# A change to a kernel

A Trainium2 kernel in raw Bass for eight cores. Each change is traced through the code before it is run; then its result is given, and at the end why.

## The reference

~~~python
import jax, jax.numpy as jnp
from jax import lax
import numpy as np
D_MODEL = 1024
BATCH = 8
SEQ = 8192
DEPTH = 1
DEC_BATCH = 32
DEC_SEQ = 2048
PAST_LEN = 128
MIX_WIDTH = D_MODEL
W_A = MIX_WIDTH // 2
W_B = MIX_WIDTH - W_A
HEAD_DIM = 64
N_HEADS_A = W_A // HEAD_DIM
N_HEADS_B = W_B // HEAD_DIM
CONV_A = 3
CONV_B = 31
RMS_EPS = 1e-6
LN_EPS = 1e-5
IN_COLS = 4 * W_A + 3 * W_B
SPLITS = (W_A, 2 * W_A, 3 * W_A, 4 * W_A, 4 * W_A + W_B, 4 * W_A + 2 * W_B)
kernel_name = "hybrid_gated_conv_conformer_encoder"
def rmsnorm(x, g):
    xf = x.astype(jnp.float32)
    y = xf * lax.rsqrt(jnp.mean(xf * xf, axis=-1, keepdims=True) + RMS_EPS)
    return (y * g.astype(jnp.float32)).astype(x.dtype)
def dwconv(x, w):
    k = w.shape[0]
    pad = k // 2
    return lax.conv_general_dilated(
        x, w[:, None, :].astype(x.dtype), window_strides=(1,), padding=[(pad, pad)],
        dimension_numbers=("NWC", "WIO", "NWC"), feature_group_count=x.shape[-1])
def head_layernorm(x, g, b):
    bsz, L, _ = x.shape
    xf = x.astype(jnp.float32).reshape(bsz, L, N_HEADS_B, HEAD_DIM)
    mu = jnp.mean(xf, axis=-1, keepdims=True)
    var = jnp.mean(jnp.square(xf - mu), axis=-1, keepdims=True)
    y = ((xf - mu) * lax.rsqrt(var + LN_EPS)).reshape(bsz, L, W_B)
    return (y * g.astype(jnp.float32) + b.astype(jnp.float32)).astype(x.dtype)
def mixer_layer(x, c, norm_g, w_ada, b_ada, w_in, conv_a_w, conv_b_w, conv_b_b, ln_g, ln_b, w_out):
    mod = jax.nn.silu(c) @ w_ada + b_ada
    shift, scale, gate = jnp.split(mod, 3, axis=-1)
    h = rmsnorm(x, norm_g) * (1.0 + scale[:, None, :]) + shift[:, None, :]
    p = h @ w_in
    a_in, a_b, a_c, a_z, b_v, b_g, b_z = jnp.split(p, SPLITS, axis=-1)
    y_a = a_b * dwconv(a_c * a_in, conv_a_w) * jax.nn.silu(a_z)
    u = b_v * jax.nn.sigmoid(b_g)
    u = dwconv(u, conv_b_w) + conv_b_b
    y_b = jax.nn.silu(head_layernorm(u, ln_g, ln_b)) * jax.nn.silu(b_z)
    y = jnp.concatenate([y_a, y_b], axis=-1) @ w_out
    return x + gate[:, None, :] * y
def run_trunk(x, c, norm_g, w_ada, b_ada, w_in, conv_a_w, conv_b_w, conv_b_b, ln_g, ln_b, w_out, final_g):
    for l in range(DEPTH):
        x = mixer_layer(x, c, norm_g[l], w_ada[l], b_ada[l], w_in[l], conv_a_w[l],
                        conv_b_w[l], conv_b_b[l], ln_g[l], ln_b[l], w_out[l])
    return rmsnorm(x, final_g)
def setup_inputs(seed: int = 0) -> dict:
    key = jax.random.key(seed)
    ks = jax.random.split(key, 16)
    f32 = jnp.float32
    D = D_MODEL
    x_prompt = jax.random.normal(ks[0], (BATCH, SEQ, D), f32)
    x_sample = jax.random.normal(ks[1], (DEC_BATCH, DEC_SEQ, D), f32)
    c_prompt = jax.random.normal(ks[2], (BATCH, D), f32)
    c_sample = jax.random.normal(ks[3], (DEC_BATCH, D), f32)
    norm_g = 1.0 + 0.02 * jax.random.normal(ks[4], (DEPTH, D), f32)
    w_ada = jax.random.normal(ks[5], (DEPTH, D, 3 * D), f32) * (D ** -0.5)
    b_ada = 0.02 * jax.random.normal(ks[6], (DEPTH, 3 * D), f32)
    w_in = jax.random.normal(ks[7], (DEPTH, D, IN_COLS), f32) * (D ** -0.5)
    conv_a_w = jax.random.normal(ks[8], (DEPTH, CONV_A, W_A), f32) * (CONV_A ** -0.5)
    conv_b_w = jax.random.normal(ks[9], (DEPTH, CONV_B, W_B), f32) * (CONV_B ** -0.5)
    conv_b_b = 0.02 * jax.random.normal(ks[10], (DEPTH, W_B), f32)
    ln_g = 1.0 + 0.02 * jax.random.normal(ks[11], (DEPTH, W_B), f32)
    ln_b = 0.02 * jax.random.normal(ks[12], (DEPTH, W_B), f32)
    w_out = jax.random.normal(ks[13], (DEPTH, MIX_WIDTH, D), f32) * (MIX_WIDTH ** -0.5)
    final_g = 1.0 + 0.02 * jax.random.normal(ks[14], (D,), f32)
    return {"x_prompt": x_prompt, "x_sample": x_sample, "c_prompt": c_prompt, "c_sample": c_sample,
            "norm_g": norm_g, "w_ada": w_ada, "b_ada": b_ada, "w_in": w_in,
            "conv_a_w": conv_a_w, "conv_b_w": conv_b_w, "conv_b_b": conv_b_b,
            "ln_g": ln_g, "ln_b": ln_b, "w_out": w_out, "final_g": final_g}
def reference(x_prompt, x_sample, c_prompt, c_sample, norm_g, w_ada, b_ada, w_in,
              conv_a_w, conv_b_w, conv_b_b, ln_g, ln_b, w_out, final_g):
    y_prompt = run_trunk(x_prompt, c_prompt, norm_g, w_ada, b_ada, w_in, conv_a_w,
                         conv_b_w, conv_b_b, ln_g, ln_b, w_out, final_g)
    y_sample = run_trunk(x_sample, c_sample, norm_g, w_ada, b_ada, w_in, conv_a_w,
                         conv_b_w, conv_b_b, ln_g, ln_b, w_out, final_g)
    return (y_prompt, y_sample)
~~~

## The kernel

This version passes the check below. Parts that the changes do not touch are left out, as marked.

~~~python
import contextlib
import numpy as np
import concourse.bass as bass
import concourse.mybir as mybir
from concourse.bass_utils import run_bass_kernel_spmd
F32 = mybir.dt.float32
BF16 = mybir.dt.bfloat16
AF = mybir.ActivationFunctionType
ALU = mybir.AluOpType
D = 1024
NT = 512
WA_ = 512
# ... lines 13 to 19 left out
PH = 8
MT = 1024
SH = 5
class Tracker:
# ... lines 24 to 39 left out
    def _sem(self, key):
        if key not in self.sems:
            self.nsem += 1
            self.sems[key] = self.stack.enter_context(self.nc.semaphore("sm%d" % self.nsem))
            self.count[key] = 0
        return self.sems[key]
    def _need(self, eng, evs):
        need = {}
        for ev in evs:
            if ev is None:
                continue
            k, v = ev
            if v > need.get(k, 0):
                need[k] = v
        for k, v in need.items():
            if self.waited[eng].get(k, 0) >= v:
                continue
            self.waited[eng][k] = v
            sem = self.sems[k]
            self.streams[eng].append(lambda e, sem=sem, v=v: e.wait_ge(sem, v))
    def _deps(self, eng, reads, writes):
        evs = []
        for b in reads:
            evs.append(self.lastw.get(b))
        for b in writes:
            evs.append(self.lastw.get(b))
# ... lines 66 to 73 left out
    def op(self, eng, fn, reads=(), writes=(), signal=True):
        self._touch(reads, writes)
        self._need(eng, self._deps(eng, reads, writes))
        self.pending[eng].append((tuple(reads), tuple(writes)))
        if signal:
            self.count[eng] += 1
            v = self.count[eng]
            sem = self.sems[eng]
            self.streams[eng].append(lambda e, fn=fn, sem=sem: fn(e).then_inc(sem, 1))
            ev = (eng, v)
            for rs, ws in self.pending[eng]:
                for b in rs:
                    self.readers.setdefault(b, []).append(ev)
                for b in ws:
                    self.lastw[b] = ev
                    self.readers[b] = []
            self.pending[eng] = []
        else:
            self.streams[eng].append(lambda e, fn=fn: fn(e))
    def dma(self, eng, fn, reads=(), writes=(), semkey=None):
        self._touch(reads, writes)
        self._sem(semkey)
        self._need(eng, self._deps(eng, reads, writes))
        self.count[semkey] += 16
        v = self.count[semkey]
        sem = self.sems[semkey]
        self.streams[eng].append(lambda e, fn=fn, sem=sem: fn(e).then_inc(sem, 16))
        ev = (semkey, v)
        for b in reads:
            self.readers.setdefault(b, []).append(ev)
        for b in writes:
            self.lastw[b] = ev
            self.readers[b] = []
        return ev
# ... lines 108 to 117 left out
class Ring:
# ... lines 119 to 121 left out
    def next(self, pin=False):
# ... lines 123 to 126 left out
        if pin:
            self.pinned.add(j)
        return self.bufs[j], (self.name, j)
    def unpin(self, key):
        self.pinned.discard(key[1])
def build_nc(seq_tiles=SEQ_TILES):
    nseq = len(seq_tiles)
    ntiles = sum(seq_tiles)
    nmac = ntiles // 2
    mac_seq, mac_first, mac_last, mac_halo = [], [], [], []
    nb = 0
    for s, n in enumerate(seq_tiles):
        for t in range(n // 2):
            mac_seq.append(s)
            mac_first.append(t == 0)
            mac_last.append(t == n // 2 - 1)
            if t == n // 2 - 1:
                mac_halo.append(None)
            else:
                mac_halo.append(nb)
                nb += 1
    HC = 16 * nb
    nc = bass.Bass("TRN2", target_bir_lowering=False)
    x_d = nc.dram_tensor("x", [ntiles * NT, D], F32, kind="ExternalInput").ap()
    cT_d = nc.dram_tensor("cT", [D, nseq], F32, kind="ExternalInput").ap()
    ng_d = nc.dram_tensor("ngT", [128, 8], F32, kind="ExternalInput").ap()
    wada_d = nc.dram_tensor("w_ada", [D, 3 * D], F32, kind="ExternalInput").ap()
    badaT_d = nc.dram_tensor("b_adaT", [128, 24], F32, kind="ExternalInput").ap()
    bgate_d = nc.dram_tensor("b_gate", [nseq, D], F32, kind="ExternalInput").ap()
    win_d = nc.dram_tensor("w_in", [D, INC], F32, kind="ExternalInput").ap()
# ... lines 157 to 161 left out
    wout_d = nc.dram_tensor("w_out", [D, D], F32, kind="ExternalInput").ap()
    fg_d = nc.dram_tensor("fg", [1, D], F32, kind="ExternalInput").ap()
    y_d = nc.dram_tensor("y", [ntiles * NT, D], F32, kind="ExternalOutput").ap()
    gate_d = nc.dram_tensor("gate_scratch", [nseq, D], F32).ap()
    u_d = nc.dram_tensor("u_scratch", [2, 512, PH, 128], BF16).ap()
    uh_d = nc.dram_tensor("uh_scratch", [512, PH, 2 * max(nb, 1)], BF16).ap()
# ... lines 168 to 170 left out
    with contextlib.ExitStack() as st:
# ... lines 172 to 177 left out
        w_out_sb = sb("w_out_sb", [128, 8, D], BF16)
        WC = Ring("wc", [sb("wc%d" % i, [128, 4 * SH * 128], BF16) for i in range(2)], T)
        V = sb("V", [128, 32, 132], BF16)
        VH = sb("VH", [128, 32, 2 * max(nb, 1)], BF16)
# ... lines 182 to 184 left out
        t1H = sb("t1H", [128, 4, max(nb, 1)], BF16)
        ga = sb("ga", [128, 4, PH, 128], BF16)
        gb = sb("gb", [128, 4, PH, 128], BF16)
        XN = Ring("xn", [sb("xn%d" % i, [128, PH, 128], BF16) for i in range(2)], T)
        BR = Ring("br", [sb("br%d" % i, [128, PH, 128], BF16) for i in range(2)], T)
# ... lines 190 to 203 left out
        fg_bc = sb("fg_bc", [128, D], F32)
        gate_bc = sb("gate_bc", [128, D], F32)
        xs = sb("xs", [128, 4, D + 2], BF16)
# ... lines 207 to 212 left out
        XB = Ring("xb", [sb("xb%d" % i, [128, D + 1], F32) for i in range(6)], T)
# ... lines 214 to 223 left out
        def small_load(t, d, key):
            T.dma("sync", lambda e: e.dma_start(out=t[:], in_=d), writes=[key], semkey=("ld", key))
        small_load(cT_sb, cT_d.rearrange("(k p) s -> p k s", p=128), "cT")
        identf, ifkey = TP.next(pin=True)
# ... lines 228 to 230 left out
        for xb in XB.bufs:
            T.op("vector", lambda e, xb=xb: e.memset(xb[:, D:D + 1], float(np.sqrt(RMS_EPS * D))), writes=["xeps"])
# ... lines 233 to 240 left out
        def load_w(blk, kh, after=()):
            c = slice(blk * NT, (blk + 1) * NT)
            k0 = kh * 4
            T.dma("gpsimd", lambda e: e.dma_start(out=w_in_sb[:, k0:k0 + 4, c],
                                                  in_=win_d[k0 * 128:(k0 + 4) * 128, c].rearrange("(k p) c -> p k c", p=128)),
                  reads=list(after), writes=[("w_in", blk, kh)], semkey=("wl", blk, kh))
        wo_st = {}
        def wo_load(n):
            kc, c = divmod(n, 4)
            w, wkey = wo_st[n] = WS.next(pin=True)
            T.dma("sync", lambda e: e.dma_start(out=w[:], in_=wout_d[kc * 128:(kc + 1) * 128, c * 256:(c + 1) * 256]),
                  writes=[wkey], semkey=("ws", wkey[1]))
        def wo_mul(n, eng="gpsimd"):
            kc, c = divmod(n, 4)
            w, wkey = wo_st.pop(n)
            T.op(eng, lambda e: e.tensor_tensor(out=w_out_sb[:, kc, c * 256:(c + 1) * 256], in0=w[:], in1=gate_bc[:, c * 256:(c + 1) * 256], op=ALU.mult),
                 reads=[wkey, "gate_bc"], writes=[("w_out", kc, c)])
            WS.unpin(wkey)
        def wo_step(n):
            wo_mul(n)
            if n + 3 < 32:
                wo_load(n + 3)
        a_bufs = {}
        def a_load(i, subs=range(4), after=()):
            m, q = divmod(i, 2)
            for sub in subs:
                xbuf, xkey = XB.next(pin=True)
                T.dma("sync", lambda e, xbuf=xbuf, r=4 * q + sub: e.dma_start(out=xbuf[:, 0:D], in_=x_v[m, r]),
                      reads=list(after), writes=[xkey], semkey=("xl", xkey[1]))
                a_bufs[sub] = (xbuf, xkey)
# ... lines 271 to 278 left out
        def a_scale(xbuf, xkey, dst, dkey, c, np_=128, eng="scalar"):
            if eng == "scalar":
                T.op("scalar", lambda e: e.activation(out=dst[0:np_], in_=xbuf[0:np_, 0:D], func=AF.Copy, scale=rsA[0:np_, c:c + 1]),
                     reads=[xkey, ("rsA", c)], writes=[dkey])
            else:
                T.op("gpsimd", lambda e: e.tensor_scalar(out=dst[0:np_], in0=xbuf[0:np_, 0:D], scalar1=rsA[0:np_, c:c + 1], scalar2=1.0,
                                                         op0=ALU.mult, op1=ALU.mult),
                     reads=[xkey, ("rsA", c)], writes=[dkey])
            XB.unpin(xkey)
# ... lines 288 to 290 left out
        def xbar(i, sub):
            hT = hTb[i % 2]
            T.dma("sync", lambda e: e.dma_start_transpose(out=hT[:, :, sub * 128:(sub + 1) * 128], in_=xs[:, sub, 0:D]),
                  reads=[("xs", sub)], writes=[("hTs", i % 2, sub)], semkey=("xt", i % 2, sub))
        def h_mod(i, kc, eng="scalar"):
            hT, s = hTb[i % 2], mac_seq[i // 2]
            r, w = [("hTs", i % 2, sub) for sub in range(4)] + ["gsT", "shT"], [("hT", i % 2, kc)]
            if eng == "scalar":
                T.op("scalar", lambda e: e.activation(out=hT[:, kc, :], in_=hT[:, kc, :], func=AF.Identity, scale=gsT[:, kc, s:s + 1],
                                                      bias=shT[:, kc, s:s + 1]), reads=r, writes=w)
            else:
                T.op("vector", lambda e: e.tensor_scalar(out=hT[:, kc, :], in0=hT[:, kc, :], scalar1=gsT[:, kc, s:s + 1],
                                                         scalar2=shT[:, kc, s:s + 1], op0=ALU.mult, op1=ALU.add), reads=r, writes=w)
        def turn_tile(i):
            hT, s = hTb[i % 2], mac_seq[i // 2]
            for kc in range(8):
                pb, pkey = PB.next()
                pt = pb[:].bitcast(BF16)
                for sub in range(4):
                    pe_transpose(xs[:, sub, kc * 128:(kc + 1) * 128], ("xs", sub), 128, pt, pkey, sub * 128, sub == 3)
                T.op("vector", lambda e, pt=pt, kc=kc: e.tensor_scalar(out=hT[:, kc, :], in0=pt[:, 0:NT], scalar1=gsT[:, kc, s:s + 1],
                                                                       scalar2=shT[:, kc, s:s + 1], op0=ALU.mult, op1=ALU.add),
                     reads=[pkey, "gsT", "shT"], writes=[("hT", i % 2, kc)])
        def mod_load(kc, third, pin=False):
            xbuf, xkey = XB.next(pin=pin)
            T.dma("sync", lambda e: e.dma_start(out=xbuf[:, 0:D], in_=wada_d[kc * 128:(kc + 1) * 128, third * D:(third + 1) * D]),
                  writes=[xkey], semkey=("xl", xkey[1]))
            return xbuf, xkey
        a_load(0)
        for sub in range(4):
            xbuf, xkey = a_bufs[sub]
            c = a_square(xbuf, [xkey], xs[:, sub, 0:D + 1], ("xs", sub))
            a_scale(xbuf, xkey, xs[:, sub, 0:D], ("xs", sub), c, eng="gpsimd")
        order = [(blk, kh) for blk in (5, 4, 0, 2, 3, 1, 6) for kh in range(2)]
        mbank, mbkey = PB.next(pin=True)
        for kc in range(8):
            for third in (1, 0):
                xbuf, xkey = mod_load(kc, third)
                for h in range(2):
                    q = (1 - third) * 2 + h
                    T.op("tensor", lambda e, xbuf=xbuf, kc=kc, h=h, q=q: e.matmul(
                        mbank[32 * q:32 * q + 32, :], lhsT=scT[:, kc, :], rhs=xbuf[:, h * NT:(h + 1) * NT],
                        start=(kc == 0), stop=(kc == 7), tile_position=(0, 32 * q)),
                        reads=["scT", xkey], writes=[mbkey], signal=(h == 1))
                if (kc, third) == (5, 1):
                    for n, (blk, kh) in enumerate(order):
                        load_w(blk, kh, after=[xkey] if n == 0 else [])
# ... lines 338 to 343 left out
            if kc >= 4:
                for k2 in (2 * kc - 8, 2 * kc - 7):
                    pb, pkey = PB.next()
                    pt = pb[:].bitcast(BF16)
                    for sub in range(4):
                        pe_transpose(xs[:, sub, k2 * 128:(k2 + 1) * 128], ("xs", sub), 128, pt, pkey, sub * 128, sub == 3)
                    T.op("scalar", lambda e, pt=pt, k2=k2: e.activation(out=hTb[0][:, k2, :], in_=pt[:, 0:NT], func=AF.Copy),
                         reads=[pkey], writes=[("hT", 0, k2)])
        mbuf, mkey = TP.next(pin=True)
        T.op("vector", lambda e: e.tensor_copy(out=mbuf[:], in_=mbank[:]), reads=[mbkey], writes=[mkey])
        PB.unpin(mbkey)
# ... lines 355 to 359 left out
        for third, dst, dkey in ((1, gsT, "gsT"), (0, shT, "shT")):
            bias = badaT[:, third * 8:third * 8 + 8].rearrange("p (h b) -> p h b", h=2).unsqueeze(3).to_broadcast([128, 2, 4, nseq])
            T.op("vector", lambda e, third=third, dst=dst, bias=bias: e.tensor_tensor(
                out=dst[:].rearrange("p (h b) s -> p h b s", h=2), in0=mt5[:, 1 - third, :, :, 0:nseq], in1=bias, op=ALU.add),
                reads=[mtkey, "badaT"], writes=[dkey])
            if third == 1:
                T.op("vector", lambda e: e.tensor_tensor(out=gsT[:], in0=gsT[:], in1=ngT[:].unsqueeze(2).to_broadcast([128, 8, nseq]), op=ALU.mult),
                     reads=["gsT", "ngT"], writes=["gsT"])
        TP.unpin(mkey)
        TP.unpin(ifkey)
        for kc in range(8):
# ... lines 371 to 375 left out
        a_load(1, after=[("w_in", 5, 1)])
        T.dma("sync", lambda e: e.dma_start(out=wtap, in_=wt_d), writes=gbkeys, semkey=("ld", "wtap"))
# ... lines 378 to 381 left out
        def halo_load():
            for c0 in range(0, nb, 8):
                xbuf, xkey = XB.next(pin=True)
                nrow = 16 * min(8, nb - c0)
                xn, xnkey = XN.next(pin=True)
                bs = [(m, b) for m, b in enumerate(mac_halo) if b is not None and c0 <= b < c0 + 8]
                for m, b in bs:
                    T.dma("sync", lambda e, xbuf=xbuf, b=b, c0=c0, m=m: e.dma_start(
                        out=xbuf[16 * (b - c0):16 * (b - c0) + 16, 0:D], in_=x_d[(m + 1) * MT:(m + 1) * MT + 16, :]),
                        writes=[(xkey, b)] + ([xkey] if b == c0 else []), semkey=("hl", b))
                hal.append((c0, nrow, xbuf, xkey, xn[:].rearrange("p r c -> p (r c)"), xnkey, [xkey] + [(xkey, b) for m, b in bs]))
        def halo_scale():
            for c0, nrow, xbuf, xkey, xnf, xnkey, keys in hal:
                jb, jkey = TP.next()
                c = a_square(xbuf, keys, TPT[jkey[1]][:].bitcast(BF16)[:, 0:D + 1], jkey, nrow)
                a_scale(xbuf, xkey, xnf, xnkey, c, np_=nrow)
        def halo_turn():
            for k2 in range(8):
                pb, pkey = PB.next()
                pt = pb[:].bitcast(BF16)
                for n, (c0, nrow, xbuf, xkey, xnf, xnkey, keys) in enumerate(hal):
                    pe_transpose(xnf[0:nrow, k2 * 128:(k2 + 1) * 128], xnkey, nrow, pt, pkey, 16 * c0, n == len(hal) - 1)
                T.op("scalar", lambda e, pt=pt, k2=k2: e.activation(out=hTh(k2), in_=pt[:, 0:HC], func=AF.Copy),
                     reads=[pkey], writes=[("hh", k2)] + Vkeys)
            for c0, nrow, xbuf, xkey, xnf, xnkey, keys in hal:
                XN.unpin(xnkey)
            segs = {}
            for m, b in enumerate(mac_halo):
                if b is not None:
                    lo, hi = segs.get(mac_seq[m], (16 * b, 16 * b))
                    segs[mac_seq[m]] = (min(lo, 16 * b), max(hi, 16 * b + 16))
            hkeys = [("hh", kc) for kc in range(8)]
            for mt_, op in ((gsT, ALU.mult), (shT, ALU.add)):
                for s, (lo, hi) in segs.items():
                    hv = t1[:, :, 1, 0:3, :].rearrange("p j r n -> p j (r n)").rearrange("p j (k c) -> p j k c", k=2)[:, :, :, lo:hi]
                    T.op("gpsimd", lambda e, mt_=mt_, op=op, s=s, lo=lo, hi=hi, hv=hv: e.tensor_tensor(
                        out=hv, in0=hv, in1=mt_[:, :, s:s + 1].rearrange("p (j k) s -> p j k s", j=4).to_broadcast([128, 4, 2, hi - lo]), op=op),
# ... lines 419 to 428 stand in the diff
            T.dma("sync", lambda e: e.dma_start(out=wc_d[h], in_=w), reads=keys, writes=[("wcd", h)], semkey=("wcs", h))
        wc_slot = {}
        def wc_load(h):
            w, wkey = WC.next(pin=True)
            T.dma("sync", lambda e: e.dma_start(out=w[:], in_=wc_d[h]), reads=[("wcd", h)], writes=[wkey], semkey=("wcl", wkey[1]))
            wc_slot[h] = (w, wkey)
        gate_st = {}
        def gate_load(kc):
            gate_st[kc] = mod_load(kc, 2, pin=True)
        def gate_piece(kc):
            if kc == 0:
                gate_st["bank"] = PB.next(pin=True)
                gate_st["bias"] = TP.next(pin=True)
                bb, bk = gate_st["bias"]
                for q in range(4):
                    T.dma("sync", lambda e, q=q: e.dma_start(out=bb[32 * q:32 * q + nseq, 0:256], in_=bgate_d[:, q * 256:(q + 1) * 256]),
                          writes=[(bk, q)] + ([bk] if q == 0 else []), semkey=("gb", q))
            bank, bkey = gate_st["bank"]
            xbuf, xkey = gate_st[kc]
            for q in range(4):
                T.op("tensor", lambda e, q=q: e.matmul(
                    bank[32 * q:32 * q + 32, 0:256], lhsT=scT[:, kc, :], rhs=xbuf[:, q * 256:(q + 1) * 256],
                    start=(kc == 0), stop=(kc == 7), tile_position=(0, 32 * q)),
                    reads=["scT", xkey], writes=[bkey], signal=(q == 3))
            XB.unpin(xkey)
            if kc == 7:
                bb, bk = gate_st["bias"]
                for q in range(4):
# ... lines 457 to 459 left out
                    T.dma("sync", lambda e, q=q: e.dma_start(out=gate_d[:, q * 256:(q + 1) * 256], in_=bb[32 * q:32 * q + nseq, 0:256]),
                          reads=[bk, (bk, q)], writes=[("gate_d", q)], semkey=("st_gate", q))
                TP.unpin(bk)
                PB.unpin(bkey)
        def load_gate(s):
            T.dma("sync", lambda e: e.dma_start(out=gate_bc[:], in_=gate_d[s:s + 1, :].partition_broadcast(128)),
                  reads=[("gate_d", q) for q in range(4)], writes=["gate_bc"], semkey="ld_gate")
        def mm1(i, col0, n=NT):
            bank, bkey = PB.next()
            blk = col0 // NT
            if i is None:
                for kc in range(8):
                    T.op("tensor", lambda e, bank=bank, kc=kc: e.matmul(bank[:, 0:n], lhsT=w_in_sb[:, kc, col0:col0 + 128], rhs=hTh(kc),
                                                                        start=(kc == 0), stop=(kc == 7)),
                         reads=[("w_in", blk, kc // 4), ("hh", kc)] + Vkeys, writes=[bkey], signal=(kc == 7))
                return bank, bkey
            hT = hTb[i % 2]
            for kc in range(8):
                T.op("tensor", lambda e, bank=bank, kc=kc: e.matmul(bank[:, 0:n], lhsT=w_in_sb[:, kc, col0:col0 + 128], rhs=hT[:, kc, 0:n],
                                                                    start=(kc == 0), stop=(kc == 7)),
                     reads=[("w_in", blk, kc // 4), ("hT", i % 2, kc)] + ([("hTs", i % 2, sub) for sub in range(4)] if kc == 7 else []),
# ... lines 481 to 493 left out
        def gated_rows(grp, m, q, j):
            if m == nmac - 1 and q == 1:
                return hTb[0][:, 4 * grp + j, :], ("hT", 0, 4 * grp + j)
            return (gb if grp else ga)[:, j, 4 * q:4 * q + 4, :].rearrange("p r n -> p (r n)"), ("gb" if grp else "ga", j, q)
# ... lines 498 to 501 left out
        KIND = {"glu": (5, 4, AF.Tanh, 0.5), "a1": (0, 2, AF.Copy, 1.0), "a2": (3, 1, AF.Silu, 1.0)}
        def second(kind, i, j, t, tkey, bank, bkey):
            if kind == "glu":
                u_mul(j, t, tkey, bank, bkey)
            elif kind == "a1":
# ... lines 507 to 510 left out
        def pair_half(kind, i, j, h):
            ba, bb_, func, scale = KIND[kind]
            bank, bkey = mm1(i, (bb_ if h else ba) * NT + j * 128)
            if h == 0:
                t, tkey = half[kind] = TP.next(pin=True)
                act_to(t, tkey, bank, bkey, func, scale)
            else:
                t, tkey = half.pop(kind)
                second(kind, i, j, t, tkey, bank, bkey)
                TP.unpin(tkey)
        def pair(kind, i, j):
            pair_half(kind, i, j, 0)
            pair_half(kind, i, j, 1)
        def pair_all(kind, i, mid=None):
            ba, bb_, func, scale = KIND[kind]
            held = []
            for j in range(4):
                bank, bkey = mm1(i, ba * NT + j * 128)
                t, tkey = TP.next(pin=True)
                act_to(t, tkey, bank, bkey, func, scale)
                held.append((t, tkey))
            if mid is not None:
                mid()
            for j in range(4):
# ... lines 535 to 537 left out
                TP.unpin(tkey)
        def halo_pairs(kind):
            ba, bb_, func, scale = KIND[kind]
            for j in range(4):
# ... lines 542 to 545 left out
                if kind == "glu":
                    uh, uhkey = halo_u
# ... lines 548 to 551 left out
                    T.dma("sync", lambda e, j=j: e.dma_start(out=uh_d[j * 128:(j + 1) * 128],
                                                             in_=uh[:, j * HC:(j + 1) * HC].rearrange("p (s n) -> p s n", s=PH)),
                          reads=[uhkey, (uhkey, j)], writes=[("uhd", j)], semkey=("uh", j))
# ... lines 555 to 559 left out
        def halo_back():
            for j in range(4):
                T.dma("sync", lambda e, j=j: e.dma_start(out=VH[:, 8 * j:8 * j + 8, :],
                                                         in_=uh_d[j * 128:(j + 1) * 128].rearrange("(g c) s n -> (c s) g n", c=16)),
                      reads=[("uhd", j)], writes=[("VH", j)], semkey=("vh", j))
        def u_store(i, j):
            m, q = divmod(i, 2)
            T.dma("sync", lambda e: e.dma_start(out=u_d[m % 2, j * 128:(j + 1) * 128, 4 * q:4 * q + 4, :],
                                                in_=u_sb[:, j, :].rearrange("p (s n) -> p s n", s=4)),
                  reads=[("u", j)], writes=[("ud", m % 2, q, j)], semkey=("us", q, j))
        def v_left(m):
            if mac_first[m]:
                T.op("gpsimd", lambda e: e.memset(V[:, :, 0:2], 0.0), writes=["Vl"])
            else:
                T.op("gpsimd", lambda e: e.tensor_copy(out=V[:, :, 0:2], in_=V[:, :, 128:130]), reads=[("V", j) for j in range(4)], writes=["Vl"])
        def v_right(m):
            b = mac_halo[m]
            if b is None:
                T.op("gpsimd", lambda e: e.memset(V[:, :, 130:132], 0.0), writes=["Vr"])
            else:
                T.op("gpsimd", lambda e: e.tensor_copy(out=V[:, :, 130:132], in_=VH[:, :, 2 * b:2 * b + 2]), reads=[("VH", j) for j in range(4)], writes=["Vr"])
        def v_load(m, j):
            T.dma("sync", lambda e: e.dma_start(out=V[:, 8 * j:8 * j + 8, 2:130],
                                                in_=u_d[m % 2, j * 128:(j + 1) * 128].rearrange("(g c) s n -> (c s) g n", c=16)),
                  reads=[("ud", m % 2, 0, j), ("ud", m % 2, 1, j)], writes=[("V", j)], semkey=("vl", j))
# ... lines 585 to 587 left out
        def tick():
            for st_ in list(lnq):
# ... lines 590 to 595 left out
        def conv(m, h):
            j = h // 2
            bank, bkey = PB.next(pin=True)
            w, wkey = wc_slot.pop(h)
            for g in range(4):
                for k in range(SH):
                    T.op("tensor", lambda e, g=g, k=k: e.matmul(
                        bank[:, g * 128:(g + 1) * 128], lhsT=V[:, 4 * h + g, k:k + 128], rhs=w[:, (g * SH + k) * 128:(g * SH + k + 1) * 128],
                        start=(k == 0), stop=(k == SH - 1)),
                        reads=[wkey, ("V", j), "Vl", "Vr"], writes=[bkey], signal=(g == 3 and k == SH - 1))
            WC.unpin(wkey)
            ob = []
            ls, lskey = LS.next(pin=True)
# ... lines 609 to 617 left out
            def evac():
                if spare(TP) < 2:
                    return False
                ob.extend(TP.next(pin=True))
# ... lines 622 to 624 left out
                PB.unpin(bkey)
# ... lines 626 to 630 left out
            def square():
                sqb.extend(SQ.next(pin=True))
                T.op("scalar", lambda e: e.activation(out=sqb[0][:], in_=ob[0], func=AF.Square, scale=0.125), reads=[ob[1]], writes=[sqb[1]])
            def var():
                T.op("vector", lambda e: e.reduce_sum(out=ls[:, 2, :], in_=sqb[0][:].rearrange("p (r c) -> p r c", r=PH), axis=mybir.AxisListType.X),
                     reads=[sqb[1], lskey], writes=[lskey])
                SQ.unpin(sqb[1])
            def scale():
                if h % 2 == 0:
                    if spare(XN) < 1:
                        return False
                    xb_.extend(XN.next(pin=True))
# ... lines 643 to 649 left out
                TP.unpin(ob[1])
                LS.unpin(lskey)
            steps = [evac, lambda: (mean(), centre()) and None, square, var, scale]
            if h % 2 == 1:
                got = []
                def turn():
                    if len(BR.pinned) == len(BR.bufs):
                        return False
                    got.extend(BR.next(pin=True))
                    br, brkey = got
                    xn, xnkey = xb_
                    T.dma("sync", lambda e: e.dma_start_transpose(out=br[:], in_=xn[:].rearrange("p r c -> p (r c)")),
                          reads=[xnkey, (xnkey, 0), (xnkey, 1)], writes=[brkey], semkey=("yt", brkey[1]))
                    XN.unpin(xnkey)
                    return None
                tts = {}
                def swish(q):
                    def f():
# ... lines 668 to 670 left out
                        tts[q] = TP.next(pin=True)
# ... lines 672 to 675 left out
                        if q == 1:
                            BR.unpin(brkey)
                        return None
                    return f
                def gated(q):
                    def f():
# ... lines 682 to 686 left out
                        TP.unpin(ttkey)
# ... lines 688 to 692 left out
            lnq.append(steps)
# ... lines 694 to 699 left out
        def t1_rows1(m):
# ... lines 701 to 708 left out
        def t1_rows0(m):
# ... lines 710 to 717 left out
        def conv_a(m, q, j, eng="vector"):
# ... lines 719 to 721 left out
            def tap0():
                if spare(TP) < 2:
                    return False
                box.extend(TP.next(pin=True))
                acc, akey = box
                T.op(eng, lambda e: e.tensor_scalar(out=acc, in0=tv[:, 0:NT], scalar1=caT[:, j * KA:j * KA + 1], scalar2=None, op0=ALU.mult),
                     reads=tr, writes=[akey])
            def tap(k):
                acc, akey = box
                T.op(eng, lambda e, k=k: e.scalar_tensor_tensor(out=acc, in0=tv[:, k * 128:k * 128 + NT],
# ... lines 732 to 734 left out
            def gate():
                acc, akey = box
                gv, gkey = gated_rows(0, m, q, j)
                T.op(eng, lambda e: e.tensor_tensor(out=gv, in0=acc, in1=gv, op=ALU.mult),
                     reads=[akey, gkey], writes=[gkey])
                ready.add((0, m, q, j))
                TP.unpin(akey)
            lnq.append([tap0, lambda: tap(1), lambda: tap(2), gate])
        d_bufs = {}
        def d_load(m, q, sub):
            xbuf, xkey = XB.next(pin=True)
            T.dma("sync", lambda e: e.dma_start(out=xbuf[:, 0:D], in_=x_v[m, 4 * q + sub]), writes=[xkey], semkey=("xl", xkey[1]))
            d_bufs[(m, q, sub)] = (xbuf, xkey)
        fin = []
        def d_group(m, q, n):
            sub, h = divmod(n, 2)
            r = 4 * q + sub
            bank, bkey = PB.next()
            for kc in range(8):
                assert (kc // 4, m, q, kc % 4) in ready
                gv, gkey = gated_rows(kc // 4, m, q, kc % 4)
                T.op("tensor", lambda e, kc=kc, gv=gv: e.matmul(
                    bank[:], lhsT=gv[:, sub * 128:(sub + 1) * 128], rhs=w_out_sb[:, kc, h * NT:(h + 1) * NT],
                    start=(kc == 0), stop=(kc == 7)),
                    reads=[gkey, ("w_out", kc, 2 * h), ("w_out", kc, 2 * h + 1)], writes=[bkey], signal=(kc == 7))
            tick()
            xbuf, xkey = d_bufs[(m, q, sub)]
            T.op("vector", lambda e: e.tensor_tensor(out=xbuf[:, h * NT:(h + 1) * NT], in0=bank[:], in1=xbuf[:, h * NT:(h + 1) * NT], op=ALU.add),
                 reads=[bkey, xkey], writes=[xkey])
            if h == 1:
# ... lines 765 to 767 left out
                T.op("scalar", lambda e: e.activation(out=TPT[jkey[1]][:].bitcast(BF16)[:, 0:D + 1], in_=xbuf[:], func=AF.Square, scale=1.0 / 32, accum_out=ssE[:, c:c + 1]),
                     reads=[xkey, "xeps"], writes=[jkey, ("ssE", c)])
                fin.append((xbuf, xkey, m, r, c))
        fin2 = []
        def d_pow():
# ... lines 773 to 775 left out
            fin2.append((xbuf, xkey, m, r, c))
        def d_finish():
            xbuf, xkey, m, r, c = fin2.pop(0)
            T.op("vector", lambda e: e.scalar_tensor_tensor(out=xbuf[:, 0:D], in0=xbuf[:, 0:D], scalar=rsE[:, c:c + 1], in1=fg_bc[:],
                                                            op0=ALU.mult, op1=ALU.mult),
                 reads=[xkey, ("rsE", c), "fg_bc"], writes=[xkey])
            stq.append((xbuf, xkey, m, r))
        stq = []
        def y_store():
            xbuf, xkey, m, r = stq.pop(0)
            T.dma("sync", lambda e: e.dma_start(out=y_v[m, r], in_=xbuf[:, 0:D]),
                  reads=[xkey], writes=[("ydram", xkey[1])], semkey=("xst", xkey[1]))
            XB.unpin(xkey)
        def last_of_seq(m):
            return mac_last[m] and m + 1 < nmac
        def a_next(i, n):
            if n < 4:
                xbuf, xkey = a_bufs[n]
                a_bufs[n] = (xbuf, xkey, a_square(xbuf, [xkey], xs[:, n, 0:D + 1], ("xs", n)))
            if 1 <= n < 5:
                xbuf, xkey, c = a_bufs[n - 1]
                a_scale(xbuf, xkey, xs[:, n - 1, 0:D], ("xs", n - 1), c)
# ... lines 798 to 804 stand in the diff
            pm = m - 1
            for f in ev.get(lo - 1, ()):
# ... lines 807 to 813 stand in the diff
                if g < 8:
                    j, h = divmod(g, 2)
                    pair_half("glu", i, j, h)
                elif g < 16:
                    j, h = divmod(g - 8, 2)
                    pair_half("a1", i, j, h)
# ... lines 820 to 828 stand in the diff
                elif g < 36:
                    zb(i, g - 32)
                else:
                    zb(i - 1, g - 40)
                for f in ev.get(g, ()):
                    f()
        def events(i):
            m, q = divmod(i, 2)
            pm = m - 1
            nxt = i + 1 if i + 1 < ntiles else None
            last = i == ntiles - 1
            ev = {}
            def at(g, f, *a):
                ev.setdefault(g, []).append(lambda: f(*a))
            if q == 1 and i > 1:
                at(-1, v_left, m)
                at(-1, v_right, m)
                at(-1, t1_rows1, m)
            for j in range(4):
                if i > 1:
                    at(2 * j + 1, u_store, i, j)
                    if q == 1:
                        at(2 * j + 5, v_load, m, j)
            if q == 1 and i > 1:
                at(15, t1_rows0, m)
            if q == 1:
                cg = LAST if last else CONV if i > 1 else CONV_0
                if i > 1:
                    at(5, wc_load, 0)
                    at(5, wc_load, 1)
                for n, g in enumerate(cg):
                    at(g, conv, m, n)
                    if n + 2 < 8:
                        at(g, wc_load, n + 2)
            if nxt is not None and i > 0:
                for n in range(6 if i > 1 else 0):
                    at(1 + 2 * n, a_next, nxt, n)
                for n in range(8):
                    at((24 if i > 1 else 28) + n, h_mod, nxt, n)
            if pm >= 0:
                for sub in range(4):
                    if last:
                        continue
                    at((-1, -1, 9, 11)[sub], d_load, pm, q, sub)
                    at(18 + 2 * sub, d_pow)
                    at(20 + 2 * sub, d_finish)
                    at(22 + 2 * sub, y_store)
                if q == 1 and last_of_seq(pm) and not last:
                    at(24, load_gate, mac_seq[m])
                    for n in range(3):
                        at(25, wo_load, n)
                if (q == 1 and last_of_seq(pm) or q == 0 and pm > 0 and last_of_seq(pm - 1)) and not last:
                    for n in range(32):
                        k, g = divmod(29 + n * 20 // 32, 36)
                        if k == 1 - q:
                            at(g, wo_step, n)
                if q == 0:
                    for j in range(4):
                        at(2 * j, conv_a, pm, 0, j)
                        at(25 + 2 * j, conv_a, pm, 1, j)
            if last:
                for j in range(4):
                    at(32 + j, conv_a, m, 0, j)
                    at(25 + 2 * j, conv_a, m, 1, j)
            if i + 2 < ntiles and i > 0:
                for sub in range(4):
                    at((27, 29, 31, 33)[sub] if pm >= 0 else 32 + sub, a_load, i + 2, (sub,))
            return ev
        halo_u = BR.next(pin=True)
        halo_u = (halo_u[0][:].rearrange("p r c -> p (r c)"), halo_u[1])
        pair_all("glu", 0)
        for n in range(5):
            a_next(1, n)
        for j in range(4):
            u_store(0, j)
        halo_load()
        wc_build(0, "gpsimd")
        wc_build(1, "vector")
        held = []
        for j in range(4):
            bank, bkey = mm1(0, j * 128)
# ... lines 910 to 933 stand in the diff
        T.dma("sync", lambda e: e.dma_start(out=cbb_bc[:], in_=cbb_d.partition_broadcast(128)), writes=["cbb"], semkey="ld_cbb")
        T.dma("sync", lambda e: e.dma_start(out=fg_bc[:], in_=fg_d.partition_broadcast(128)), writes=["fg_bc"], semkey="ld_fg")
# ... lines 936 to 960 stand in the diff
        for n in range(32):
            g = 32 + n * 20 // 32
            if g < 36:
                at(g, wo_step, n)
        period(1, ev, 8)
        wo_rest = [n for n in range(32) if 32 + n * 20 // 32 >= 36]
        for i in range(2, ntiles):
            ev = events(i)
            if i == 2:
                for n in wo_rest:
                    ev.setdefault(n * 20 // 32 - 4, []).append(lambda n=n: wo_step(n))
            period(i, ev)
        m = nmac - 1
        rows = [(m - 1, 1)] * (m > 0) + [(m, 0), (m, 1)]
        loads = [(a, b, sub) for a, b in rows for sub in range(4)]
        while stq:
            y_store()
        for _ in range(6):
            d_load(*loads.pop(0))
        k = 0
        for a, b in rows:
            if a == m and b == 0:
                while lnq:
                    tick()
            for n in range(8):
                d_group(a, b, n)
                if k >= 2 and k % 2 == 0:
                    d_pow()
                if k >= 4 and k % 2 == 0:
                    d_finish()
# ... lines 991 to 995 left out
            if a == m - 1 and last_of_seq(a):
                load_gate(mac_seq[m])
                for n in range(3):
                    wo_load(n)
                for n in range(32):
                    wo_step(n)
# ... lines 1002 to 1010 left out
def _core_inputs(k, x_prompt, x_sample, c_prompt, c_sample, shared):
    xs4 = x_sample[4 * k:4 * k + 4].reshape(-1, D)
# ... lines 1013 to 1027 left out
def _shared(norm_g, w_ada, b_ada, w_in, conv_a_w, conv_b_w, conv_b_b, ln_g, ln_b, w_out, final_g):
    f = lambda a: np.ascontiguousarray(np.asarray(a, dtype=np.float32))
    return {
# ... lines 1031 to 1033 left out
        "b_gate": f(np.asarray(b_ada)[0][2 * D:].reshape(1, D).repeat(5, axis=0)),
        "w_in": f(np.asarray(w_in)[0]),
# ... lines 1036 to 1040 left out
        "w_out": f(np.asarray(w_out)[0]),
        "fg": f(np.asarray(final_g).reshape(1, D)),
    }
def kernel(x_prompt, x_sample, c_prompt, c_sample, norm_g, w_ada, b_ada, w_in,
           conv_a_w, conv_b_w, conv_b_b, ln_g, ln_b, w_out, final_g):
# ... lines 1046 to 1049 left out
    shared = _shared(norm_g, w_ada, b_ada, w_in, conv_a_w, conv_b_w, conv_b_b, ln_g, ln_b, w_out, final_g)
    nc = build_nc(SEQ_TILES)
    in_maps = [_core_inputs(k, x_prompt, x_sample, c_prompt, c_sample, shared) for k in range(N_CORES)]
    res = run_bass_kernel_spmd(nc, in_maps, core_ids=list(range(N_CORES)))
    y_prompt = np.empty_like(x_prompt)
    y_sample = np.empty_like(x_sample)
    for k in range(N_CORES):
        y = res.results[k]["y"]
        y_prompt[k] = y[:8192]
        y_sample[4 * k:4 * k + 4] = y[8192:].reshape(4, 2048, D)
    return (y_prompt, y_sample)
~~~

## The check

Each version is built for the chip and then run in the instruction-level simulator with its race detector on. The run must end, and the outputs must be finite and agree with the reference within bounds. A version can fail by a data race, a semaphore race, a deadlock, NaN or inf, wrong values, a read of memory that it has not written, or a refusal by the build. The simulator fills memory that was never written with NaN and refuses most reads of bytes that still belong to an earlier tile.

## Change 1, to the kernel above

~~~diff
--- before.py
+++ after.py
@@ -419,10 +419,12 @@
                         reads=hkeys + ["gsT", "shT"], writes=hkeys + Vkeys)
         NWC = 4 * SH * 128
         wc_stage = [(w[:], [("wc", n)]) for n, w in enumerate(WC.bufs)]
-        wc_stage.append((ga[:].rearrange("p j r n -> p (j r n)")[:, 0:NWC], [("ga", j, q) for j in range(4) for q in range(2)]))
-        wc_stage.append((V[:].rearrange("p g c -> p (g c)")[:, 0:NWC], [("V", j) for j in range(4)] + ["Vl", "Vr"]))
+        wflat = w_out_sb[:].rearrange("p k c -> p (k c)")
+        for n in range(3):
+            wc_stage.append((wflat[:, n * NWC:(n + 1) * NWC], [("w_out", kc, c) for kc in range(8) for c in range(4)
+                                                              if n * NWC < kc * D + c * 256 + 256 and kc * D + c * 256 < (n + 1) * NWC]))
         def wc_build(h, eng):
-            w, keys = wc_stage[h % 4]
+            w, keys = wc_stage[h if h < 5 else h - 3]
             T.op(eng, lambda e: e.tensor_tensor(
                 out=w.rearrange("p (a c) -> p a c", c=16), in0=wtap[:, h * 160:(h + 1) * 160].unsqueeze(2).to_broadcast([128, 160, 16]),
                 in1=mask[:].unsqueeze(1).to_broadcast([128, 160, 16]), op=ALU.mult), reads=gbkeys + ["mask"], writes=keys)
@@ -798,7 +800,7 @@
             if 2 <= n < 6 and i > 2:
                 xbar(i, n - 2)
         CONV = (14, 17, 20, 23, 25, 27, 29, 31)
-        CONV_0 = (17, 20, 23, 42, 24, 27, 30, 32)
+        CONV_0 = (11, 13, 15, 41, 43, 26, 29, 32)
         LAST = (9, 11, 13, 15, 33, 35, 25, 26)
         def period(i, ev, lo=0):
             m, q = divmod(i, 2)
@@ -807,7 +809,7 @@
                 f()
             order = list(range(lo, 36))
             if i == 1:
-                order = list(range(8, 24)) + list(range(40, 44)) + list(range(24, 36))
+                order = list(range(8, 16)) + list(range(40, 44)) + list(range(24, 36))
             if i == ntiles - 1:
                 order = list(range(16)) + list(range(32, 36)) + list(range(24, 32))
             for g in order:
@@ -820,9 +822,6 @@
                 elif g < 24:
                     if pm >= 0:
                         d_group(pm, q, g - 16)
-                    elif q == 1:
-                        j, h = divmod(g - 16, 2)
-                        pair_half("a2", 0, j, h)
                 elif g < 32:
                     j, h = divmod(g - 24, 2)
                     pair_half("a2", i, j, h)
@@ -910,24 +909,30 @@
             t, tkey = TP.next(pin=True)
             act_to(t, tkey, bank, bkey, AF.Copy)
             held.append((t, tkey))
+        wc_build(2, "gpsimd")
         turn_tile(1)
+        wc_build(3, "gpsimd")
         for j in range(4):
             pair("glu", 1, j)
             u_store(1, j)
             if j == 1:
-                wc_build(2, "gpsimd")
-            if j == 2:
-                wc_build(3, "vector")
-        halo_scale()
+                halo_scale()
+        if nb:
+            halo_turn()
         for j in range(4):
             bank, bkey = mm1(0, 2 * NT + j * 128)
             t, tkey = held[j]
             second("a1", 0, j, t, tkey, bank, bkey)
             TP.unpin(tkey)
+        for j in range(4):
+            v_load(0, j)
+        wc_load(0)
+        wc_load(1)
         if ntiles > 2:
             a_load(2, after=[("w_in", 1, 1)])
+        for j in range(4):
+            pair("a2", 0, j)
         if nb:
-            halo_turn()
             halo_pairs("glu")
             halo_pairs("a1")
             halo_back()
@@ -936,25 +941,22 @@
         ev = events(1)
         def at(g, f, *a):
             ev.setdefault(g, []).insert(0, lambda: f(*a))
-        for h, g, eng in ((4, 8, "gpsimd"), (5, 9, "vector"), (6, 11, "gpsimd"), (7, 12, "vector")):
-            at(g, wc_build, h, eng)
-        at(13, wc_load, 0)
-        for j in range(4):
-            at(13, v_load, 0, j)
-        at(14, wc_load, 1)
+        P = list(range(8, 16)) + list(range(40, 44)) + list(range(24, 36))
+        for h, p, eng in ((4, 0, "gpsimd"), (5, 1, "vector"), (6, 3, "gpsimd"), (7, 4, "vector")):
+            at(P[p], wc_build, h, eng)
         if ntiles > 2:
             for n in range(5):
-                at(10 + 2 * n, a_next, 2, n)
+                at(P[2 + 2 * n], a_next, 2, n)
             for sub in range(4):
-                at(43, xbar, 2, 3 - sub)
-        at(15, t1_rows1, 0)
-        at(15, BR.unpin, halo_u[1])
-        at(15, t1_rows0, 0)
-        at(15, v_right, 0)
-        at(15, v_left, 0)
+                at(P[11], xbar, 2, 3 - sub)
+        at(P[0], BR.unpin, halo_u[1])
+        at(P[1], v_right, 0)
+        at(P[1], v_left, 0)
+        at(P[7], t1_rows1, 0)
+        at(P[7], t1_rows0, 0)
         for n in range(8):
-            at((14, 14, 17, 19, 20, 22, 41, 42)[n], gate_load, n)
-            at((40, 41, 42, 43, 24, 25, 26, 27)[n], gate_piece, n)
+            at(P[(3, 3, 5, 7, 9, 11, 11, 12)[n]], gate_load, n)
+            at(P[10 + n], gate_piece, n)
         at(28, load_gate, 0)
         for n in range(3):
             at(29, wo_load, n)
~~~

### Trace

**Step 1. The hunks, in order.**
- Hunk 1: `wc_stage` keeps the two WC buffers and replaces the `ga` and `V` slices with three slices of `w_out_sb`. `wc_build` now picks `h if h < 5 else h - 3`.
- Hunk 2: `CONV_0` becomes `(11, 13, 15, 41, 43, 26, 29, 32)`.
- Hunk 3: the order of period 1 drops groups 16..23.
- Hunk 4: the `elif q == 1` branch with `pair_half("a2", 0, ...)` goes.
- Hunk 5: builds 2 and 3, `halo_scale`, `halo_turn`, `v_load(0, j)`, `wc_load(0)`, `wc_load(1)` and `pair("a2", 0, j)` move ahead of period 1.
- Hunk 6: the events of period 1 are placed through a list `P`. This covers builds 4 to 7, `a_next`, `xbar`, the BR unpin, the V edges, the t1 rows, `gate_load` and `gate_piece`. The `load_gate` and `wo_load` lines stay as they were.

**Step 2. Staging in `w_out_sb`.** NWC = 4·5·128 = 2560, and three slices take 7680 of the 8192 columns, so they fit. For n = 0 the key test `kc * D + c * 256 < 2560` admits kc 0 and 1 fully and kc 2 with c 0 and 1, which is exactly 2560 columns. Slice 1 covers 2560..5120 and slice 2 covers 5120..7680; both borders are multiples of 256. Builds 5, 6, 7 reuse slices 2, 3, 4. Each build's DMA has `reads=keys`, so a rebuild waits for the earlier store through the tracker's readers list, as does a later `wo_mul` writing `("w_out", kc, c)`. The staging slices remain BF16 in SBUF, written on GpSimd or VectorE. This closes.

**Step 3. Is `wtap` still intact for builds 4 to 7?** `wtap` is loaded with `writes=gbkeys`, and the builds read `gbkeys`. The builds stand at P[0], P[1], P[3], P[4] = groups 8, 9, 11, 12. The `zb(0, ...)` calls run at 40..43, after all four in program order. The body of `zb` is left out, but group order puts it later.

**Step 4. V and the convolutions.** `u_store(1, j)` runs in the glu loop before `v_load(0, j)`, so both `("ud", 0, q, j)` keys have writers. The edges `v_left` and `v_right` run at P[1] = 9, after `halo_back`. `conv(0, 0)` at 11 finds `wc_slot[0]` and unpins its WC slot, and the same group then issues `wc_load(2)`, whose build came before `turn_tile(1)`. `wc_load(4)` comes at 15, after build 4 at 8. `wc_load(5)` at 41 follows build 5 at 9, and 6 and 7 at 43 and 26 follow groups 11 and 12. No `wc_d` slice is read early.

**Step 5. The halo moves.** `halo_turn` now precedes the `second("a1", 0, ...)` calls. The halo view is `t1[:, :, 1, 0:3, :]`, scaled through `hv`. The destination of the a1 product lies in omitted lines 481 to 493, so which rows of `t1` tile 0 writes cannot be confirmed. The index 1 in `hv` looks like the second half, whereas tile 0 is q = 0. Nothing printed shows an overlap.

**Step 6. `pair("a2", 0, j)` earlier.** `ga` is no longer a staging buffer, so these writes no longer meet one. Tile 0's `hT` is overwritten by `xbar(2, ...)` at P[11] = 43, issued after the body of group 43, `zb(0, 3)`. The readers of `("hTs", 0, sub)` are recorded, so the DMA waits for them.

**Step 7. XB pins, six slots.** `halo_scale` frees two, then `a_load(2)` pins four. At P[3] two gate loads make six. P[4] frees one and P[5] takes one; P[6] and P[7] do the same, and so do P[8] and P[9]. P[10] frees sub 3 and, through `gate_piece(0)`, one more, leaving four. At P[11] `insert(0, ...)` puts loads 6 and 5 before piece 1: six, then five. At P[12] load 7 makes six, then piece 2 leaves five. No overflow. `a_load(3)` begins at group 32, after the gate pieces.

**Step 8. When is `gate_scratch` written relative to its read?** The unrolled list is P[0..7] = 8..15, P[8..11] = 40..43, P[12..23] = 24..35. The pieces are placed by `at(P[10 + n], gate_piece, n)`:
- n = 0: P[10] = 42
- n = 1: P[11] = 43
- n = 2: P[12] = 24
- n = 6: P[16] = 28
- n = 7: P[17] = 29

The only DMA writing `gate_d` sits under `if kc == 7:` in `gate_piece`, so it is created at group 29. The old placement had piece 7 at group 27.

The unchanged line is `at(28, load_gate, 0)`. Group 28 is P[16], one position before group 29. `load_gate(0)` reads `gate_d[0:1, :].partition_broadcast(128)` with `reads=[("gate_d", q) for q in range(4)]`.

**Step 9. Can the tracker repair that order?** `_deps` collects `self.lastw.get(b)` for each read key. At group 28 no instruction has written `("gate_d", q)`, so each lookup gives `None`, and `_need` skips it with `if ev is None: continue`. The load therefore carries no wait on the gate store. When `gate_piece(7)` is traced at group 29, its stores have `writes=[("gate_d", q)]` and find the load among the readers. They therefore wait for the load's semaphore. That is a write-after-read order: the read completes first on every schedule. It also rules out a race and a cycle, since the load stands earlier on the same sync queue and has no dependence on the stores.

**Step 10. What does the load fetch?** `gate_scratch` is an internal DRAM tensor with no `kind`, and this is its first access. No earlier line writes it. The bytes read are unwritten, and the simulator holds NaN there. `gate_bc` is then used by `wo_mul` from group 32 on, without a reload before the first sequence ends, so the bad values would enter `w_out_sb` and every projection of sequence 0.

**Step 11. Remaining places.** `wo_load` at 29 loads weights only. The BR unpin at P[0] follows the halo stores, whose readers protect the slot. `t1_rows1` and `t1_rows0` stay at group 15. No earlier failure appears in the printed lines.

**Step 12. Weighing.** The read of `gate_scratch` before its only writer is certain on every schedule. It is fixed by program order, group 28 against group 29, and the dependence tracker turns it into a strict wrong order instead of a race. Step 5 leaves an unseen possibility of wrong values, ranked below. The forecast is a read of never-written memory at `load_gate(0)`. The nearest alternative is a report of the same fault as NaN.

Verdict before the run: it reads memory that it has not written, or goes out of bounds (chance of passing: 4 in 100).

### Result

The version produced NaN or inf.

~~~text
NonfiniteError: gate_scratch has 131072 nan elements, 100%
~~~

## Trying a fix

Steps 8 to 10 found it: `load_gate(0)` at group 28 precedes the only `gate_d` stores, in `gate_piece(7)` at P[17] = 29. The message's 131072 elements at 100% NaN are 128 broadcast partitions times D = 1024 of `gate_scratch`. The load must follow that piece, yet precede `wo_step` at 32.

~~~diff
--- before.py
+++ after.py
@@ -958,5 +958,5 @@
             at(P[(3, 3, 5, 7, 9, 11, 11, 12)[n]], gate_load, n)
             at(P[10 + n], gate_piece, n)
-        at(28, load_gate, 0)
+        at(30, load_gate, 0)
         for n in range(3):
             at(29, wo_load, n)
~~~

At group 30 the four `("gate_d", q)` keys have writers, so the load waits for the stores, and `wo_mul` from 32 waits for `gate_bc`. The stores stand earlier on the sync queue, so no cycle forms, and no ring count changes. The remaining risk is a fault that the early stop hid, such as the halo view in `t1` of step 5, where lines are left out; it weighs less than the cure. Chance of passing: 83 in 100.

The patched version passed the check.

The run confirms the order: with `load_gate` at group 30 the fault is cured and no second one shows. It adds no more order than the read needs. It gives up two groups of lead between the load and `wo_mul` at 32; group 31 is another place that the printed order allows. The pass does not prove each moved hunk alone, and the patched version was not run on a chip.

## Why change 1 failed

The rule comes from the code: the tracker orders a read only after a write already traced. The kernel before the change had the same load line at group 28; it was protected because piece 7, with the stores to `gate_d`, stood at group 27. The event list does not follow the producer when `P` moves it.

By the code a chip would be harmed too (not run): the load takes whatever DRAM holds, and `wo_mul` scales the output weights for sequence 0 with it.

The trace in hindsight. The forecast named the right fault but not the class that the check reported: the verdict says a read of unwritten memory, while the result is NaN or inf, which step 12 ranked as the nearest alternative. The deciding steps 8 to 10 hold.

Step 1 is false in "Builds 2 and 3, `halo_scale`, `halo_turn`" moving "ahead of period 1": these already stood before `period(1, ev, 8)`; only the `v_load`, `wc_load` and `pair("a2", 0, j)` calls came out of it.

Step 2 is false in "Builds 5, 6, 7 reuse slices 2, 3, 4": those are `wc_stage` indices, so the `w_out_sb` slices are 0, 1, 2.

The write-after-read claims in steps 2, 6, 9 and 11 rest on the left-out end of `_deps`. Step 3 rests on the unseen body of `zb`.

Step 5's doubt did not come true in the check: the patched version keeps `halo_turn` before the `second("a1", 0, ...)` calls and passed. The left-out lines still hide why.

To carry over. When a hand-placed schedule is moved by a list of positions, map every producer and consumer to its position, including calls left at fixed group numbers. A tracker that looks up the last traced writer adds no wait when the consumer comes first.
